# A change to a kernel

A Trainium2 kernel in Tile. Each change is traced through the code before it is run; then its result is given, and at the end why.

## The inputs

From the reference program:

~~~python
D_MODEL = 1024
BATCH = 1
SEQ = 128
DEPTH = 2
DEC_BATCH = 1
DEC_SEQ = 256
PAST_LEN = 128
GRID_W = 64
D_CONV = D_MODEL // 2
CONV_WIDTH = 31
HEAD_DIM = 64
N_HEADS_NA = D_MODEL // 128
D_NA = N_HEADS_NA * HEAD_DIM
WIN_H_MAX = 8
WIN_W = 16
QB_W = 16
KB_W = 2 * WIN_W
ROPE_BASE = 10000.0
Q_BLOCK = 128
D_GM = D_MODEL // 2
GM_CHUNK = 128
GM_GROUPS = 4
GM_CH = D_GM // GM_GROUPS
N_BRANCH = 3
D_IN = 2 * D_CONV + 3 * D_NA + 2 * D_GM + N_BRANCH * D_MODEL
N_EGROUPS = 4
EXP_PER_GROUP = 8
N_EXPERTS = N_EGROUPS * EXP_PER_GROUP
TOP_K = 2
D_EXPERT = D_MODEL // 8
ALPHA = (2 * DEPTH) ** 0.25
BETA = (8 * DEPTH) ** -0.25
LN_EPS = 1e-5
NEG_INF = -1e30
kernel_name = "hybrid_diffusion_conv_natten_gmlp_hmoe_step"
~~~

The reference program's inputs, by name, type and shape:

~~~text
x_prompt: float32 [1, 128, 1024]
x_sample: float32 [1, 256, 1024]
cache_na_k: float32 [1, 2, 128, 8, 64]
cache_na_v: float32 [1, 2, 128, 8, 64]
c: float32 [1, 1024]
c_ctx: float32 [1024]
w_ada: float32 [2, 1024, 6144]
b_ada: float32 [2, 6144]
w_in: float32 [2, 1024, 6656]
conv_dw: float32 [2, 31, 512]
conv_b: float32 [2, 512]
conv_ln_g: float32 [2, 512]
conv_ln_b: float32 [2, 512]
conv_pw: float32 [2, 512, 1024]
na_rpb: float32 [2, 8, 15, 31]
na_out: float32 [2, 512, 1024]
gm_ln_g: float32 [2, 512]
gm_ln_b: float32 [2, 512]
gm_ws: float32 [2, 4, 128, 128]
gm_bs: float32 [2, 4, 128]
gm_out: float32 [2, 512, 1024]
w_o: float32 [2, 1024, 1024]
ln1_g: float32 [2, 1024]
ln1_b: float32 [2, 1024]
rg_w: float32 [2, 1024, 4]
rg_b: float32 [2, 4]
re_w: float32 [2, 4, 1024, 8]
re_b: float32 [2, 4, 8]
moe_w1: float32 [2, 32, 1024, 128]
moe_w3: float32 [2, 32, 1024, 128]
moe_w2: float32 [2, 32, 128, 1024]
ln2_g: float32 [2, 1024]
ln2_b: float32 [2, 1024]
~~~

## The kernel

This version passes the check below. Parts that the changes do not touch are left out, as marked.

~~~python
import math
from contextlib import ExitStack
import numpy as np
import concourse.bass as bass
import concourse.tile as tile
from concourse import mybir
F32 = mybir.dt.float32
F32R = mybir.dt.float32r
BF16 = mybir.dt.bfloat16
I32 = mybir.dt.int32
U32 = mybir.dt.uint32
AF = mybir.ActivationFunctionType
ALU = mybir.AluOpType
AX = mybir.AxisListType
PSUM = bass.MemoryType.PSUM
DRAM = bass.MemoryType.DRAM
L = 2
D = 1024
NP, NS, T = 128, 256, 384
NT = 3
H = 8
NE = 32
CAP = 64
NPAIR = 16
ALPHA = math.sqrt(2.0)
EPS = 1e-5
NEG = -1e30
BIG = 1.0e5
GRID_W, WIN_W = 64, 16
NPIECE = 72
KTAP = 31
C_ID, C_ONE, C_PERM, C_COS, C_SIN, C_I64, C_TOK, C_I32, C_I4 = 0, 128, 256, 384, 640, 896, 1024, 1032, 1064
NCONST = 1068
Q_DW, Q_CB, Q_CG, Q_CBB, Q_RW, Q_RB = 0, 124, 128, 132, 136, 456
NPAR = 496
def make_consts():
# ... lines 37 to 40 left out
    d = p % 32
    src = np.where(d < 16, p + 16, p - 16)
    perm = np.zeros((128, 128), np.float32)
    perm[src, p] = 1.0
    c[:, C_PERM:C_PERM + 128] = perm
    t = np.arange(NS)
    pos = np.stack([t // GRID_W, t % GRID_W]).astype(np.float32)
    inv = (10000.0 ** (-np.arange(0, 32, 2, dtype=np.float32) / np.float32(32))).astype(np.float32)
    axis = (p % 64) // 32
    ang = (pos[axis] * inv[(p % 16)][:, None]).astype(np.float32)
    c[:, C_COS:C_COS + NS] = np.cos(ang)
    c[:, C_SIN:C_SIN + NS] = np.sin(ang) * np.where(d < 16, -1.0, 1.0)[:, None]
# ... lines 53 to 59 left out
    tri[:, 0:128] = (p[:, None] < p[None, :])
    return c, tri
class Kern:
    def __init__(self, ctx, tc, a):
        self.ctx, self.tc, self.nc, self.a = ctx, tc, tc.nc, a
        self.side = []
    def bank(self, tag, bufs=2):
        return self.psum.tile([128, 512], F32, tag=tag, name="ps_" + tag, bufs=bufs)
    def mm3(self, out, whi, wlo, xhi, xlo, first, last):
        mm = self.nc.tensor.matmul
        mm(out, whi, xhi, start=first, stop=False)
        mm(out, whi, xlo, start=False, stop=False)
        mm(out, wlo, xhi, start=False, stop=last)
    def act(self, out, in_, f, **k):
        return self.nc.scalar.activation(out, in_, f, **k)
    def split(self, hi, lo, x, scale=1.0):
        self.act(hi, x, AF.Copy, scale=scale)
        if scale == 1.0:
            self.nc.vector.tensor_tensor(lo, x, hi.bitcast(F32), op=ALU.subtract)
        else:
            self.nc.vector.scalar_tensor_tensor(lo, x, scale, hi.bitcast(F32), op0=ALU.mult, op1=ALU.subtract)
    def rstd(self, out, var):
        nc = self.nc
        t = self.sm.tile([128, 1], F32, tag="rs", name="rs", bufs=2)
        nc.gpsimd.tensor_scalar(t, var, EPS, None, op0=ALU.add)
        nc.gpsimd.tensor_tensor(out, t, self.mhalf, op=ALU.pow)
    def step_side(self):
        for g in list(self.side):
            try:
                next(g)
            except StopIteration:
                self.side.remove(g)
    def setup(self):
        nc, tc, ctx, a = self.nc, self.tc, self.ctx, self.a
        P = lambda name, **k: ctx.enter_context(tc.tile_pool(name=name, **k))
        self.cp = P("cp", bufs=1)
        self.sm = P("sm", bufs=2)
        self.rawp = P("rawp", bufs=3)
        self.hp = P("hp", bufs=3)
        self.wrp = P("wrp", bufs=3)
        self.psum = P("psum", bufs=2, space=PSUM)
        self.dp = P("dp", bufs=1, space=DRAM)
        self.con = self.cp.tile([128, NCONST], F32, name="con")
        nc.sync.dma_start(self.con, a["con"])
        cc = self.cp.tile([128, 16], F32, name="cc")
        nc.sync.dma_start(cc, a["cc"])
        self.bT = self.cp.tile([128, L, 48], F32, name="bT")
        nc.sync.dma_start(self.bT, a["badat"].rearrange("l p j -> p l j"))
        c = self.con
        self.ident = c[:, C_ID:C_ID + 128]
        self.one512 = c[:, C_ONE:C_ONE + 128]
        self.perm = c[:, C_PERM:C_PERM + 128]
        self.mhalf = self.cp.tile([128, 1], F32, name="mhalf")
        nc.gpsimd.memset(self.mhalf, -0.5)
        self.epst = self.cp.tile([128, 1], F32, name="epst")
        nc.gpsimd.memset(self.epst, EPS)
        tri = self.hp.tile([128, 256], F32, tag="H", name="tri32")
        nc.sync.dma_start(tri, a["tri"])
        self.tri = self.cp.tile([128, 128], BF16, name="tri")
        nc.vector.tensor_copy(self.tri, tri[:, 0:128])
        self.ones = self.cp.tile([128, 128], BF16, name="ones")
        nc.vector.tensor_copy(self.ones, tri[:, 128:256])
        self.cT = self.cp.tile([128, 8, 32], F32, name="cT")
        nc.gpsimd.memset(self.cT, 0.0)
        self.act(self.cT[:, :, 0:2], cc.rearrange("p (k s) -> p k s", s=2), AF.Silu)
        self.mT = [self.cp.tile([128, 48, 2], F32, name=f"mT{l}") for l in range(L)]
        self.t_d = self.dp.tile([T, D], F32, name="t_d")
        self.y_d = self.dp.tile([2 * T, D], F32, name="y_d")
        self.x_d = self.dp.tile([T, D], F32, name="x_d")
        self.m_d = [self.dp.tile([2, 2, 2048], F32, name=f"m_d{l}") for l in range(L)]
    def ada(self, l, g):
        nc, a = self.nc, self.a
        ps = self.bank("ms")
        for kp in range(4):
            w = self.rawp.tile([128, 4096], F32, tag="raw", name="ada_w")
            nc.sync.dma_start(w, a["wada"][(l * 3 + g) * 4 + kp])
            for k in range(2):
                for t in range(4):
                    nc.tensor.matmul(ps[32 * t:32 * t + 32, :], self.cT[:, 2 * kp + k, :],
                                     w[:, k * 2048 + t * 512:k * 2048 + t * 512 + 512],
                                     start=(kp == 0 and k == 0), stop=(kp == 3 and k == 1))
            yield
        sb = self.mix.tile([128, 512], F32, tag="tmp", name="adasb", bufs=3)
        self.act(sb, ps, AF.Copy)
        yield
        p2 = self.bank("ms")
        for j in range(4):
            nc.tensor.transpose(p2[:, j * 128:(j + 1) * 128], sb[:, j * 128:(j + 1) * 128], self.ident)
        mT = self.mT[l]
        nc.vector.tensor_tensor(
            mT[:, g * 16:(g + 1) * 16, :].rearrange("p (t j) s -> p j t s", j=4),
            p2.rearrange("p (j t r) -> p j t r", j=4, t=4)[:, :, :, 0:2],
            self.bT[:, l, g * 16:(g + 1) * 16].rearrange("p (t j) -> p j t", j=4)
            .unsqueeze(3).to_broadcast([128, 4, 4, 2]),
            op=ALU.add)
        if g == 0:
            nc.vector.tensor_scalar(mT[:, 8:16, :], mT[:, 8:16, :], 1.0, None, op0=ALU.add)
        else:
            br = self.mix.tile([128, 512], F32, tag="tmp", name="adabr", bufs=3)
            nc.sync.dma_start(br, a["badar"][l * 2 + g - 1])
            nc.vector.tensor_tensor(sb, sb, br, op=ALU.add)
            for t in range(4):
                nc.gpsimd.dma_start(self.m_d[l][g - 1, :, t * 512:(t + 1) * 512], sb[32 * t:32 * t + 2, :])
        yield
    def run(self, gen):
        for _ in gen:
            pass
    def start_stream(self, l):
        self.chunks = {}
        self.prepped = {}
    def fetch(self, l, n):
        w = self.rawp.tile([128, 4096], F32, tag="raw", name="w_raw")
        self.nc.sync.dma_start(w, self.a["wst"][l * (NPIECE // 4) + n])
        self.chunks[l, n] = w
    def prep(self, l, n):
        if n >= NPIECE or (l, n) in self.prepped:
            return
        if (l, n // 4) not in self.chunks:
            self.fetch(l, n // 4)
        raw = self.chunks[l, n // 4][:, (n % 4) * 1024:(n % 4 + 1) * 1024]
        w = self.wrp.tile([128, 2, 1024], F32R, tag="wr", name="wr")
        self.split(w[:, 0, :], w[:, 1, :], raw)
        self.prepped[l, n] = w
    def make_hT(self, l, x):
        nc = self.nc
        hi = self.hp.tile([128, 8, T], F32R, tag="H", name="hThi")
        lo = self.hp.tile([128, 8, T], F32R, tag="H", name="hTlo")
        mT = self.mT[l]
        for d in range(8):
            ps = self.bank(("sc", "tp")[d % 2])
            for i in range(NT):
                nc.tensor.transpose(ps[:, i * 128:(i + 1) * 128], x[:, i, d * 128:(d + 1) * 128], self.ident)
            h = self.mix.tile([128, T], F32, tag="tmp", name="htmp", bufs=3)
            nc.vector.tensor_scalar(h[:, 0:128], ps[:, 0:128], mT[:, 8 + d, 1:2], mT[:, d, 1:2],
                                    op0=ALU.mult, op1=ALU.add)
            nc.vector.tensor_scalar(h[:, 128:T], ps[:, 128:T], mT[:, 8 + d, 0:1], mT[:, d, 0:1],
                                    op0=ALU.mult, op1=ALU.add)
            self.split(hi[:, d, :], lo[:, d, :], h)
        self.hhi, self.hlo = hi, lo
    def mm_ws(self, w, nk, ndb, rhi, rlo):
        wv = w.rearrange("p z (k c) -> p z k c", k=nk)
        out = []
        for b in range(ndb):
            ps = self.bank("mm")
            for k in range(nk):
                self.mm3(ps[:, :T], wv[:, 0, k, b * 128:(b + 1) * 128], wv[:, 1, k, b * 128:(b + 1) * 128],
                         rhi[:, k, :], rlo[:, k, :], k == 0, k == nk - 1)
            out.append(ps)
        return out
    def mm_ts(self, w, kh, ps, xhi, xlo):
        wv = w.rearrange("p z (k c) -> p z k c", k=4)
        for i in range(NT):
            o = ps[i][:, 0:256]
            for k in range(4):
                kk = kh * 4 + k
                st, en = kh == 0 and k == 0, kh == 1 and k == 3
                mm = self.nc.tensor.matmul
                s = slice(i * 128, (i + 1) * 128)
                mm(o, xhi[:, kk, s], wv[:, 0, k, :], start=st, stop=False)
                mm(o, xhi[:, kk, s], wv[:, 1, k, :], start=False, stop=False)
                mm(o, xlo[:, kk, s], wv[:, 0, k, :], start=False, stop=en)
    def conv(self, l):
        nc = self.nc
        par = self.par
        W = 399
        for d in range(4):
            acc = self.mix.tile([128, W], F32, tag="cacc", name="cacc", bufs=1)
# ... lines 227 to 245 left out
        sq = self.B.tile([128, 4, T], F32, tag="B", name="csq")
# ... lines 247 to 251 left out
        rs = self.mix.tile([128, T], F32, tag="tmp", name="crs", bufs=3)
# ... lines 253 to 255 left out
        hb = self.sm.tile([128, 8], F32, tag="chb", name="chb", bufs=1)
        nc.vector.tensor_scalar(hb, par[:, Q_CG:Q_CG + 8], 0.5, None, op0=ALU.mult)
        hi = self.B.tile([128, 4, T], F32R, tag="B", name="cvhi")
        lo = self.B.tile([128, 4, T], F32R, tag="B", name="cvlo")
        for d in range(4):
            v = y[:, d, :T]
            nc.vector.tensor_tensor(v, v, rs, op=ALU.mult)
            th = self.mix.tile([128, T], F32, tag="tmp", name="cth", bufs=3)
# ... lines 264 to 270 left out
    def gmlp(self, l):
        nc, a = self.nc, self.a
        gw = self.B.tile([128, 1536], F32, tag="B", name="gmw")
        nc.sync.dma_start(gw[:, 0:512], a["wsT"][l])
        nc.sync.dma_start(gw[:, 512:1024], a["bs"][l:l + 1, :].to_broadcast([128, 512]))
        gb = self.B.tile([128, 1024], F32, tag="B", name="gmgb")
        nc.sync.dma_start(gb, a["gmgb"][l:l + 1, :].to_broadcast([128, 1024]))
        u, v = self.u, self.gv
        self.act(u, u, AF.Gelu_apprx_tanh)
        self.act(v, v, AF.Gelu_apprx_tanh)
        yield
        st = self.sm.tile([128, NT, 6], F32, tag="gst", name="gst", bufs=1)
        mv = self.sm.tile([128, NT, 2], F32, tag="gmv", name="gmv", bufs=1)
        rs = self.sm.tile([128, NT], F32, tag="grs", name="grs", bufs=1)
# ... lines 285 to 295 left out
        hi = self.B.tile([128, 4, T], F32R, tag="B", name="gmhi")
        lo = self.B.tile([128, 4, T], F32R, tag="B", name="gmlo")
        for g in range(4):
# ... lines 299 to 302 left out
            t = self.mix.tile([128, T], F32, tag="tmp", name="gmt", bufs=3)
# ... lines 304 to 311 left out
    def attn(self, l, j):
# ... lines 313 to 316 left out
        bias = self.B.tile([128, 2, 2, T], F32, tag="B", name="bias")
        nc.sync.dma_start(bias, a["bias"][l * 4 + j])
        cv = mix.tile([128, 128], F32, tag="cv", name="cv", bufs=2)
        nc.sync.dma_start(cv, a["ctxv"][l * 4 + j])
        rp = self.bank("ms")
        nc.tensor.matmul(rp[:, 0:256], self.perm, q[:, 128:T], start=True, stop=True)
        nc.tensor.matmul(rp[:, 256:512], self.perm, k[:, 128:T], start=True, stop=True)
        cos, sin = self.con[:, C_COS:C_COS + NS], self.con[:, C_SIN:C_SIN + NS]
        t1 = mix.tile([128, 512], F32, tag="tmp", name="rt", bufs=3)
# ... lines 326 to 337 left out
        kn = mix.tile([128, 128], F32, tag="kn", name="kn", bufs=2)
        self.act(kn, pk[:, 0:128], AF.Copy)
        nc.gpsimd.dma_start(a["newk"][l][:, j * 128:(j + 1) * 128], kn)
        pp = mix.tile([128, 2, 128], F32, tag="pp", name="pp", bufs=1)
        mxp = sm.tile([128, 2], F32, tag="mxp", name="mxp")
        sep = sm.tile([128, 2], F32, tag="sep", name="sep")
# ... lines 344 to 351 left out
        S = []
        for qt in range(2):
            s2 = mix.tile([128, 2, T], F32, tag="s2", name="s2", bufs=2)
            mx = sm.tile([128, 2], F32, tag="mx", name="mx")
            se = sm.tile([128, 2], F32, tag="se", name="se")
# ... lines 357 to 365 left out
            for h in range(2):
                nc.vector.tensor_scalar(s2[:, h, :], s2[:, h, :], se[:, h:h + 1], None, op0=ALU.mult)
            S.append(s2)
            yield
        pT = [mix.tile([128, 3, 256], F32, tag="pT", name="pT", bufs=2) for _ in range(2)]
        ppT = mix.tile([128, 2, 128], F32, tag="ppT", name="ppT", bufs=1)
# ... lines 372 to 375 left out
                    nc.tensor.transpose(tp[:, kt * 128:(kt + 1) * 128], S[qt][:, h, kt * 128:(kt + 1) * 128], self.ident)
                if qt == 0:
                    nc.tensor.transpose(tp[:, T:512], pp[:, h, :], self.ident)
                o = pT[h][:, :, qt * 128:(qt + 1) * 128]
                i_ = tp[:, :T].rearrange("p (k q) -> p k q", k=3)
                self.act(o, i_, AF.Copy)
                if qt == 0:
                    nc.vector.tensor_copy(ppT[:, h, :], tp[:, T:512])
            yield
        o = self.bank("sc")
        for kt in range(3):
            for h in range(2):
                b = slice(h * 64, h * 64 + 64)
                hc = slice(j * 128 + h * 64, j * 128 + h * 64 + 64)
                lt = v[:, 1 + kt, hc] if kt < 2 else cv[:, h * 64:h * 64 + 64]
                nc.tensor.matmul(o[b, 128:T], lt, pT[h][:, kt, :], start=kt == 0, stop=kt == 2)
        for h in range(2):
            b = slice(h * 64, h * 64 + 64)
            hc = slice(j * 128 + h * 64, j * 128 + h * 64 + 64)
            nc.tensor.matmul(o[b, 0:128], v[:, 0, hc], ppT[:, h, :], start=True, stop=True)
        self.split(atthi[:, j, :], attlo[:, j, :], o[:, :T])
        yield
    def mixer(self, l):
        nc, tc, a = self.nc, self.tc, self.a
        T_ = AF.Tanh
        st = self.state = {}
        Bt = lambda name, dt=F32, shape=(4, T): self.B.tile([128, *shape], dt, tag="B", name=name)
        tmp = lambda name: self.mix.tile([128, T], F32, tag="tmp", name=name, bufs=3)
        self.pad = Bt("pad", shape=(4, 429))
        nc.gpsimd.memset(self.pad, 0.0)
        acc = {}
        gates = {}
        ada_q = []
        if l == 0:
            ada_q = [(0, 1), (0, 2), (1, 0)]
        else:
            ada_q = [(1, 1), (1, 2)]
        seq = []
        for d in range(4):
            seq += [("a", d), ("b", d)]
        seq += [("gu", d) for d in range(4)]
        seq += [("gv", n) for n in range(4)]
        seq += [("v", n) for n in range(4)]
        for j in range(4):
            seq += [("q", j), ("k", j), ("z", 0, 2 * j), ("z", 0, 2 * j + 1), ("p", 0, j)]
        for br in (1, 2):
            for j in range(4):
                seq += [("z", br, 2 * j), ("z", br, 2 * j + 1), ("p", br, j)]
        seq[-4], seq[-3], seq[-2] = seq[-3], seq[-2], seq[-4]
        seq += [("o", n) for n in range(8)]
        assert len(seq) == NPIECE
        self.qk = {}
        self.merged = None
        for n, it in enumerate(seq):
            kind = it[0]
            for m in range(n, min(n + 3, NPIECE)):
                self.prep(l, m)
            if n % 4 == 2:
                for c in range(n // 4 + 1, min(n // 4 + 3, NPIECE // 4)):
                    if (l, c) not in self.chunks:
                        self.fetch(l, c)
            if n >= 8 and ada_q and n % 9 == 8:
                self.side.append(self.ada(*ada_q.pop(0)))
            self.step_side()
            w = self.prepped.pop((l, n))
            if kind in ("a", "b", "gu", "q", "k", "z"):
                ps, = self.mm_ws(w, 8, 1, self.hhi, self.hlo)
                ps = ps[:, :T]
            if kind == "a":
                acc["a"] = tmp("ga")
                self.act(acc["a"], ps, AF.Copy)
            elif kind == "b":
                d = it[1]
                th = tmp("gth")
                self.act(th, ps, T_, scale=0.5)
                nc.vector.scalar_tensor_tensor(self.pad[:, d, 15:143], th[:, 0:128], 1.0, acc["a"][:, 0:128],
                                               op0=ALU.add, op1=ALU.mult)
                nc.vector.scalar_tensor_tensor(self.pad[:, d, 158:414], th[:, 128:T], 1.0, acc["a"][:, 128:T],
                                               op0=ALU.add, op1=ALU.mult)
                if d == 0:
                    self.convgen = self.conv(l)
                    self.side.append(self.convgen)
            elif kind == "gu":
                if it[1] == 0:
                    self.u = Bt("u")
                self.act(self.u[:, it[1], :], ps, AF.Copy)
            elif kind in ("gv", "v"):
                ch, kh = it[1] // 2, it[1] % 2
                if it[1] == 0:
                    t = Bt("gv_" if kind == "gv" else "v_", shape=(NT, 512))
                    if kind == "gv":
                        self.gv = t
                    else:
                        self.v = t
                if kh == 0:
# ... lines 471 to 476 left out
                if it[1] == 3:
                    if kind == "gv":
                        self.side.append(self.gmlp(l))
                    else:
                        nc.gpsimd.dma_start(a["newv"][l], self.v[:, 0, :])
                        self.atthi, self.attlo = Bt("atthi", F32R), Bt("attlo", F32R)
            elif kind == "q":
                j = it[1]
                q = self.mix.tile([128, T], F32, tag="q", name="q", bufs=2)
                self.act(q, ps, AF.Copy, scale=0.125)
                k = self.mix.tile([128, 512], F32, tag="k", name="k", bufs=2)
                nc.sync.dma_start(k[:, T:512], a["ctxk"][l * 4 + j])
                self.qk[j] = (q, k)
            elif kind == "k":
                j = it[1]
                self.act(self.qk[j][1][:, 0:T], ps, AF.Copy)
                self.side.append(self.attn(l, j))
            elif kind == "z":
                if it[1] == 2 and it[2] >= 4:
                    if it[2] == 4:
                        acc["g"] = Bt("lastg")
                    g = acc["g"][:, it[2] - 4, :]
                else:
                    g = self.mix.tile([128, T], F32, tag="gate", name="gate", bufs=2)
                self.act(g, ps, T_, scale=0.5)
                gates[it[1], it[2]] = g
            elif kind == "p":
                br, j = it[1], it[2]
                if j == 0:
                    want = ("br_gm", "br_conv", None)[br]
                    if want:
                        while not hasattr(self, want):
                            self.step_side()
                    else:
                        while self.side:
                            self.step_side()
                    self.cur = (lambda: self.br_gm, lambda: self.br_conv, lambda: (self.atthi, self.attlo))[br]()
                    if br == 0:
                        self.merged = self.hp.tile([128, 8, T], F32, tag="H", name="merged")
                pss = self.mm_ws(w, 4, 2, *self.cur)
                for b in range(2):
                    d = 2 * j + b
                    g, m = gates.pop((br, d)), self.merged[:, d, :]
                    if br == 0:
                        nc.vector.scalar_tensor_tensor(m, g, 1.0, pss[b][:, :T], op0=ALU.add, op1=ALU.mult)
# ... lines 522 to 524 left out
                    if br == 2:
                        if d == 4:
                            self.mhi = self.hp.tile([128, 8, T], F32R, tag="H", name="mhi")
                            self.mlo = self.hp.tile([128, 8, T], F32R, tag="H", name="mlo")
                        for dd in range(0 if d == 4 else d, d + 1 if d >= 4 else 0):
                            self.split(self.mhi[:, dd, :], self.mlo[:, dd, :], self.merged[:, dd, :], scale=0.5)
                if br == 2 and j == 3:
                    while self.side:
                        self.step_side()
                    del self.br_gm, self.br_conv
# ... lines 535 to 544 left out
    def open_mix(self, l):
        self.pools = ExitStack()
        P = lambda name, **k: self.pools.enter_context(self.tc.tile_pool(name=f"{name}{l}", **k))
        self.B = P("B", bufs=8, reuse_waits="tile")
        self.mix = P("mix", bufs=2, reuse_waits="tile")
    def open_moe(self, l):
# ... lines 551 to 553 left out
        P = lambda name, **k: self.pools.enter_context(self.tc.tile_pool(name=f"{name}{l}", **k))
        self.row = P("row", bufs=8, reuse_waits="tile")
        self.mo = P("mo", bufs=2, reuse_waits="tile")
        R = lambda name: self.row.tile([128, 1024], F32, tag="row", name="row")
        rows = self.rows = {}
        md = self.m_d[l]
        def load(name, src):
            t = R(name)
            nc.sync.dma_start(t, src.to_broadcast([128, 1024]))
            rows[name] = t
            return t
        for s in range(2):
            load(("g1", s), md[0, s:s + 1, 0:1024])
        g = load("lg", a["ln"][l * 4:l * 4 + 1, :])
        b = load("lb", a["ln"][l * 4 + 1:l * 4 + 2, :])
        for s in range(2):
# ... lines 570 to 572 left out
            t = self.mo.tile([128, 1024], F32, tag="t", name="rtmp", bufs=2)
# ... lines 574 to 577 left out
        self.st1 = self.sm.tile([128, NT, 4, 6], F32, tag="st1", name="st1", bufs=1)
    def ln1_part(self, l, cc, ps):
        nc, a = self.nc, self.a
        cs = slice(cc * 256, (cc + 1) * 256)
        xs = self.mo.tile([128, NT, 256], F32, tag="xs", name="xs", bufs=2)
        src = a["x"] if l == 0 else self.x_d
        nc.sync.dma_start(xs, src[:, cs].rearrange("(i p) c -> p i c", p=128))
        if self.r is None:
            self.r = self.hp.tile([128, NT, D], F32, tag="H", name="r1")
# ... lines 587 to 592 left out
    def ln1_tile(self, l, i):
        nc = self.nc
        sm = self.sm
        mv = sm.tile([128, 2], F32, tag="mv1", name="mv1")
        rs = sm.tile([128, 1], F32, tag="rs1", name="rs1")
# ... lines 598 to 602 left out
        t = self.mo.tile([128, D], F32, tag="t", name="t", bufs=2)
# ... lines 604 to 607 left out
    def route_tile(self, l, i, t):
        nc, sm, mo = self.nc, self.sm, self.mo
        par = self.par
        if i == 0:
            self.E = [mo.tile([128, 3, NE], F32, tag=f"E{k}", name=f"E{k}", bufs=1) for k in range(NT)]
            self.Eb = [mo.tile([128, NE], BF16, tag=f"Eb{k}", name=f"Eb{k}", bufs=1) for k in range(NT)]
            self.RO = [mo.tile([128, 2, 128], F32, tag=f"RO{k}", name=f"RO{k}", bufs=1) for k in range(NT)]
            self.V = [mo.tile([128, 2, NE], F32, tag=f"V{k}", name=f"V{k}", bufs=1) for k in range(NT)]
            self.W = mo.tile([128, NT, 2], F32, tag="W", name="W", bufs=1)
            self.rank = mo.tile([128, NT, 2], F32, tag="rank", name="rank", bufs=1)
        tT = mo.tile([128, 8, 128], F32, tag="xT", name="tT", bufs=2)
# ... lines 619 to 631 left out
        S = lambda name, n, dt=F32: sm.tile([128, n], dt, tag=name, name=name, bufs=2)
# ... lines 633 to 659 left out
        E = self.E[i]
# ... lines 661 to 675 left out
        for c in range(2):
            nc.vector.tensor_scalar(self.RO[i][:, c, :], self.con[:, C_I64:C_I64 + 128], self.rank[:, i, c:c + 1], None,
                                    op0=ALU.is_equal)
            nc.vector.tensor_scalar(self.V[i][:, c, :], E[:, c, :], self.con[:, C_TOK + 3 * c + i:C_TOK + 3 * c + i + 1], None,
                                    op0=ALU.mult)
    def slots(self):
        nc, mo = self.nc, self.mo
        pc = self.bank("ms")
        for i in range(NT):
            nc.tensor.matmul(pc[:, 0:NE], self.ones, self.Eb[i], start=i == 0, stop=i == NT - 1)
        self.most = mo.tile([128, 1], I32, tag="most", name="most", bufs=1)
        nc.vector.tensor_reduce(self.most, pc[:, 0:NE], axis=AX.X, op=ALU.max)
        ps = self.bank("ms")
        for i in range(NT):
            for c in range(2):
                nc.tensor.matmul(ps[:, 0:NE], self.RO[i][:, c, :], self.V[i][:, c, :],
                                 start=(i == 0 and c == 0), stop=(i == NT - 1 and c == 1))
        val = mo.tile([128, NPAIR], F32, tag="val", name="val", bufs=1)
        pv = ps[:, 0:NE].rearrange("p (j two) -> p j two", two=2)
        nc.vector.tensor_copy(val[0:64, :], pv[0:64, :, 0])
        nc.vector.tensor_copy(val[64:128, :], pv[64:128, :, 1])
        c2 = mo.tile([128, NPAIR], F32, tag="c2", name="c2", bufs=1)
        z = mo.tile([128, NPAIR], F32, tag="z", name="z", bufs=1)
        nc.vector.tensor_scalar(c2, val, 1024.0, -1024.0, op0=ALU.is_ge, op1=ALU.mult)
        nc.vector.tensor_scalar(z, val, 0.5, BIG, op0=ALU.is_lt, op1=ALU.mult)
        nc.vector.scalar_tensor_tensor(val, val, -1.0, c2, op0=ALU.add, op1=ALU.add)
        nc.vector.tensor_tensor(val, val, z, op=ALU.add)
        self.src = mo.tile([128, NPAIR], I32, tag="src", name="src", bufs=1)
        self.dst = mo.tile([128, NPAIR], I32, tag="dst", name="dst", bufs=1)
        nc.vector.tensor_copy(self.src, val)
        nc.vector.scalar_tensor_tensor(self.dst, c2, -384.0 / 1024.0, val, op0=ALU.mult, op1=ALU.add)
    def fetch_moe(self, l, j):
        w = self.rawp.tile([128, 4096], F32, tag="raw", name="w13")
        self.nc.sync.dma_start(w, self.a["w13"][l * NPAIR + j])
        w2 = self.wrp.tile([128, 2048], F32, tag="wr", name="w2")
        self.nc.sync.dma_start(w2, self.a["w2"][l * NPAIR + j])
        self.mw[j] = (w, w2)
    def experts(self, l):
        nc, mo, tc = self.nc, self.mo, self.tc
        xg = [mo.tile([128, D], F32, tag=f"xg{k}", name=f"xg{k}", bufs=1) for k in range(3)]
        for k in range(3):
            nc.gpsimd.memset(xg[k], 0.0)
        scat = []
        def gather(j):
            nc.gpsimd.indirect_dma_start(
                out=xg[j % 3], out_offset=None, in_=self.t_d,
                in_offset=bass.IndirectOffsetOnAxis(ap=self.src[:, j:j + 1], axis=0),
                bounds_check=T - 1, oob_is_err=False)
        def tr(j):
            xT = mo.tile([128, 8, 128], F32, tag="xT", name="xT", bufs=2)
            for z in range(2):
                ps = self.bank("tp")
                for d in range(4):
                    dd = z * 4 + d
                    nc.tensor.transpose(ps[:, d * 128:(d + 1) * 128], xg[j % 3][:, dd * 128:(dd + 1) * 128], self.ident)
                o = xT[:, z * 4:z * 4 + 4, :].rearrange("p d t -> p (d t)")
                if z == 0:
                    self.act(o, ps, AF.Copy)
                else:
                    nc.vector.tensor_copy(o, ps)
            return xT
        def up(j, xT):
            w = self.mw[j][0].rearrange("p (e k c) -> p e k c", e=2, k=8)
            ps = self.bank("mm")
            for k in range(8):
                for e in range(2):
                    nc.tensor.matmul(ps[e * 64:(e + 1) * 64, 0:256], xT[:, k, e * 64:(e + 1) * 64], w[:, e, k, :],
                                     start=k == 0, stop=k == 7)
            hid = mo.tile([128, 128], F32, tag="hid", name="hid", bufs=2)
            self.act(hid, ps[:, 0:128], AF.Silu)
            nc.vector.tensor_tensor(hid, hid, ps[:, 128:256], op=ALU.mult)
            return hid
        def down(j, hid):
            w2 = self.mw[j][1].rearrange("p (e c) -> p e c", e=2)
            pt = self.bank("ms")
            nc.tensor.transpose(pt[:, 0:128], hid, self.ident)
            hT = mo.tile([128, 128], F32, tag="hidT", name="hidT", bufs=2)
            nc.vector.tensor_copy(hT, pt[:, 0:128])
            return hT, w2
        def down2(j, hT, w2):
            ys = mo.tile([128, D], F32, tag="ys", name="ys", bufs=2)
            for z in range(2):
                po = self.bank("sc")
                for e in range(2):
                    nc.tensor.matmul(po[e * 64:(e + 1) * 64, :], hT[:, e * 64:(e + 1) * 64],
                                     w2[:, e, z * 512:(z + 1) * 512], start=True, stop=True)
                if z == 0:
                    self.act(ys[:, 0:512], po, AF.Copy)
                else:
                    nc.vector.tensor_copy(ys[:, 512:1024], po)
            ins = nc.gpsimd.indirect_dma_start(
                out=self.y_d, out_offset=bass.IndirectOffsetOnAxis(ap=self.dst[:, j:j + 1], axis=0),
                in_=ys, in_offset=None, bounds_check=2 * T - 1, oob_is_err=False)
            for o in scat:
                tc.declare_no_dep(ins.ins, o.ins, reason="rows of other slots")
            scat.append(ins)
        for j in range(3):
            gather(j)
        xT = {0: tr(0)}
        hid = {}
        for j in range(NPAIR + 1):
            if j > 0:
                hT, w2 = down(j - 1, hid.pop(j - 1))
            if j + 1 < NPAIR:
                xT[j + 1] = tr(j + 1)
            if j + 3 < NPAIR and j >= 0:
                pass
            if j < NPAIR:
                if j not in self.mw:
                    self.fetch_moe(l, j)
                hid[j] = up(j, xT.pop(j))
                if 3 <= j + 3 < NPAIR:
                    gather(j + 3)
            if j > 0:
                down2(j - 1, hT, w2)
    def overflow(self, l):
        nc, a, mo, tc = self.nc, self.a, self.mo, self.tc
        most = nc.values_load(self.most[0:1, 0:1], min_val=0, max_val=T)
        with tc.If(most > CAP):
            ix = mo.tile([128, NT, NE], I32, tag="ix", name="ix", bufs=1)
            for i in range(NT):
                ov = mo.tile([128, 2], F32, tag="ov", name="ov", bufs=1)
                nc.vector.tensor_scalar(ov, self.rank[:, i, :], float(CAP), None, op0=ALU.is_ge)
                p0 = mo.tile([128, NE], F32, tag="ovp", name="p0", bufs=2)
                p1 = mo.tile([128, NE], F32, tag="ovp", name="p1", bufs=2)
                tok = self.con[:, C_TOK + i:C_TOK + i + 1]
                nc.vector.tensor_scalar(p0, self.E[i][:, 0, :], tok, ov[:, 0:1], op0=ALU.mult, op1=ALU.mult)
                nc.vector.tensor_scalar(p1, self.E[i][:, 1, :], tok, ov[:, 1:2], op0=ALU.mult, op1=ALU.mult)
                nc.vector.scalar_tensor_tensor(p0, p1, 1.0, p0, op0=ALU.mult, op1=ALU.add)
                nc.vector.tensor_scalar(p1, p1, 0.5, float(T), op0=ALU.is_ge, op1=ALU.mult)
                nc.vector.scalar_tensor_tensor(p1, p0, -1.0, p1, op0=ALU.add, op1=ALU.add)
                nc.vector.tensor_scalar(p0, p0, 0.5, BIG, op0=ALU.is_lt, op1=ALU.mult)
                nc.vector.tensor_tensor(ix[:, i, :], p0, p1, op=ALU.add)
            tT = []
            for i in range(NT):
                t = mo.tile([128, D], F32, tag="t", name="tov", bufs=2)
                nc.sync.dma_start(t, self.t_d[i * 128:(i + 1) * 128, :])
                o = mo.tile([128, 8, 128], F32, tag=("xT", "xT", "ys")[i], name=f"tTov{i}", bufs=2)
                for d in range(8):
                    ps = self.bank("tp")
                    nc.tensor.transpose(ps[:, 0:128], t[:, d * 128:(d + 1) * 128], self.ident)
                    nc.vector.tensor_copy(o[:, d, :], ps[:, 0:128])
                tT.append(o)
            with tc.For_i(0, NPAIR, 1) as it:
                ixc = mo.tile([128, NT, 2], I32, tag="ixc", name="ixc", bufs=1)
                nc.vector.tensor_copy(ixc, ix[:, :, bass.ds(it * 2, 2)])
                for e in range(2):
                    wa, wb, w2 = [mo.tile([128, D], F32, tag=f"xg{k}", name=f"wov{k}", bufs=1) for k in range(3)]
                    w13 = a["w13"][bass.ds(it + l * NPAIR, 1)].rearrange("o p c -> p (o c)")
                    nc.sync.dma_start(wa, w13[:, e * 2048:e * 2048 + 1024])
                    nc.sync.dma_start(wb, w13[:, e * 2048 + 1024:e * 2048 + 2048])
                    nc.sync.dma_start(w2, a["w2"][bass.ds(it + l * NPAIR, 1)].rearrange("o p c -> p (o c)")[:, e * D:(e + 1) * D])
                    for i in range(NT):
                        ps = self.bank("mm")
# ... lines 830 to 833 left out
                        hid = mo.tile([128, 128], F32, tag="hid", name="hidov", bufs=2)
# ... lines 835 to 838 left out
                        hT = mo.tile([128, 128], F32, tag="hidT", name="hTov", bufs=2)
                        nc.vector.tensor_copy(hT, pt[:, 0:128])
                        yo = mo.tile([128, D], F32, tag="t", name="yov", bufs=2)
# ... lines 842 to 848 left out
    def ln2(self, l):
        nc, a, sm, mo = self.nc, self.a, self.sm, self.mo
        x2 = self.hp.tile([128, NT, D], F32, tag="H", name="x2")
        for i in range(NT):
            s = 1 if i == 0 else 0
            y0 = mo.tile([128, D], F32, tag="t", name="y0", bufs=2)
            y1 = mo.tile([128, D], F32, tag="ys", name="y1", bufs=2)
            nc.sync.dma_start(y0, self.y_d[i * 128:(i + 1) * 128, :])
            nc.sync.dma_start(y1, self.y_d[T + i * 128:T + (i + 1) * 128, :])
            r = x2[:, i, :]
            self.act(y0, y0, AF.Copy, scale=self.W[:, i, 0:1])
# ... lines 860 to 862 left out
            st = sm.tile([128, 2, 6], F32, tag="st2", name="st2")
            mv = sm.tile([128, 2], F32, tag="mv2", name="mv2")
            rs = sm.tile([128, 1], F32, tag="rs2", name="rs2")
            for z in range(2):
                nc.vector.bn_stats(st[:, z, :], r[:, z * 512:(z + 1) * 512])
            nc.vector.bn_aggr(mv, st)
            self.rstd(rs, mv[:, 1:2])
            nc.vector.tensor_scalar(r, r, mv[:, 0:1], rs, op0=ALU.subtract, op1=ALU.mult)
            nc.vector.tensor_tensor(r, r, self.rows["l2g"], op=ALU.mult)
            nc.vector.tensor_tensor(r, r, self.rows["l2b"], op=ALU.add)
            if l == L - 1:
                nc.sync.dma_start(a["y"][i * 128:(i + 1) * 128, :], r)
            else:
                nc.gpsimd.dma_start(self.x_d[i * 128:(i + 1) * 128, :], r)
        return x2
    def moe(self, l):
        nc, a = self.nc, self.a
        self.slots()
        md = self.m_d[l]
        def load(name, src):
            t = self.row.tile([128, 1024], F32, tag="row", name="row")
            nc.sync.dma_start(t, src.to_broadcast([128, 1024]))
            self.rows[name] = t
        for i in range(NT):
            nc.vector.tensor_tensor(self.r[:, i, :], self.r[:, i, :], self.rows["lg"], op=ALU.mult)
            nc.vector.tensor_tensor(self.r[:, i, :], self.r[:, i, :], self.rows["lb"], op=ALU.add)
        self.mw = {}
        self.experts(l)
        self.overflow(l)
        for s in range(2):
            load(("g2", s), md[1, s:s + 1, 1024:2048])
        load("l2g", a["ln"][l * 4 + 2:l * 4 + 3, :])
        load("l2b", a["ln"][l * 4 + 3:l * 4 + 4, :])
        return self.ln2(l)
    def body(self):
        nc, a = self.nc, self.a
        self.setup()
        self.start_stream(0)
        x = self.hp.tile([128, NT, D], F32, tag="H", name="x0")
        nc.sync.dma_start(x, a["x"].rearrange("(i p) c -> p i c", p=128))
        for l in range(L):
            self.par = self.cp.tile([128, NPAR], F32, tag="par", name="par", bufs=1)
            nc.sync.dma_start(self.par, a["par"][l])
            self.open_mix(l)
            if l == 0:
                self.run(self.ada(0, 0))
            self.make_hT(l, x)
            self.mixer(l)
            x = self.moe(l)
            self.pools.close()
def layout(inp):
    f = np.float32
    A = {k: np.asarray(v) for k, v in inp.items()}
    o = {}
    o["x"] = np.concatenate([A["x_prompt"].reshape(NP, D), A["x_sample"].reshape(NS, D)], 0)
    c2 = np.stack([A["c"].reshape(D), A["c_ctx"].reshape(D)], 0)
    o["cc"] = np.ascontiguousarray(c2.reshape(2, 8, 128).transpose(2, 1, 0)).reshape(128, 16)
    o["con"], o["tri"] = make_consts()
    o["wada"] = np.ascontiguousarray(
        A["w_ada"].reshape(L, 4, 2, 128, 3, 2048).transpose(0, 4, 1, 3, 2, 5)).reshape(L * 12, 128, 4096)
    b = A["b_ada"]
    br = np.zeros((L, 2, 128, 512), f)
    for g in (1, 2):
        for t in range(4):
            for s in range(2):
                br[:, g - 1, 32 * t + s, :] = b[:, g * 2048 + t * 512:g * 2048 + (t + 1) * 512]
    o["badar"] = br.reshape(L * 2, 128, 512)
    par = np.zeros((L, 128, NPAR), f)
    o["badat"] = b.reshape(L, 48, 128).transpose(0, 2, 1)
    par[:, :, Q_DW:Q_DW + 124] = A["conv_dw"].reshape(L, KTAP, 4, 128).transpose(0, 3, 2, 1).reshape(L, 128, 124)
# ... lines 933 to 942 left out
    o["par"] = par
    wst = np.empty((L, NPIECE, 128, 1024), f)
    for l in range(L):
        W = A["w_in"][l]
        n = 0
        def ws(c0, M=W, nk=8, cols=128):
            nonlocal n
            wst[l, n] = M[:, c0:c0 + cols].reshape(nk, 128, cols).transpose(1, 0, 2).reshape(128, 1024)
            n += 1
        def ts(M, c0):
            nonlocal n
            for ch in range(2):
                for kh in range(2):
                    blk = M[kh * 512:(kh + 1) * 512, c0 + ch * 256:c0 + (ch + 1) * 256]
                    wst[l, n] = blk.reshape(4, 128, 256).transpose(1, 0, 2).reshape(128, 1024)
                    n += 1
        def proj(M, j):
            ws(j * 256, M, 4, 256)
# ... lines 961 to 975 left out
        for br_ in (1, 2):
            for j in range(4):
                ws(gz[br_] + 2 * j * 128)
                ws(gz[br_] + (2 * j + 1) * 128)
                proj(pj[br_], j)
        wst[l, n - 4:n - 1] = wst[l, [n - 3, n - 2, n - 4]]
        ts(A["w_o"][l], 0)
        ts(A["w_o"][l], 512)
        assert n == NPIECE
    o["wst"] = np.ascontiguousarray(
        wst.reshape(L, NPIECE // 4, 4, 128, 1024).transpose(0, 1, 3, 2, 4)).reshape(L * NPIECE // 4, 128, 4096)
    r, cidx = np.arange(NS) // GRID_W, np.arange(NS) % GRID_W
    cs = np.clip(cidx - WIN_W // 2, 0, GRID_W - WIN_W)
# ... lines 989 to 1003 left out
    o["ln"] = np.stack([A["ln1_g"], A["ln1_b"], A["ln2_g"], A["ln2_b"]], 1).reshape(L * 4, D)
    w13 = np.concatenate([A["moe_w1"], A["moe_w3"]], 3)
    o["w13"] = np.ascontiguousarray(
        w13.reshape(L, NPAIR, 2, 8, 128, 256).transpose(0, 1, 4, 2, 3, 5)).reshape(L * NPAIR, 128, 4096)
    o["w2"] = np.ascontiguousarray(
        A["moe_w2"].reshape(L, NPAIR, 2, 128, D).transpose(0, 1, 3, 2, 4)).reshape(L * NPAIR, 128, 2048)
    return {k: np.ascontiguousarray(v) for k, v in o.items()}
def build(nc, arrays):
    a = {}
    for k, v in arrays.items():
        a[k] = nc.dram_tensor(f"in_{k}", v.shape, F32, kind="ExternalInput").ap()
    a["y"] = nc.dram_tensor("out_y", [T, D], F32, kind="ExternalOutput").ap()
    a["newk"] = nc.dram_tensor("out_k", [L, NP, 512], F32, kind="ExternalOutput").ap()
    a["newv"] = nc.dram_tensor("out_v", [L, NP, 512], F32, kind="ExternalOutput").ap()
    with tile.TileContext(nc) as tc, ExitStack() as ctx:
        k = Kern(ctx, tc, a)
        ctx.enter_context(tc.manual_schedule())
        k.body()
def kernel(**inputs):
    import concourse.bacc as bacc
    from concourse.bass_utils import run_bass_kernel_spmd
    arrays = layout(inputs)
    nc = bacc.Bacc("TRN2", target_bir_lowering=False, num_devices=1)
    build(nc, arrays)
    r = run_bass_kernel_spmd(nc, [{f"in_{k}": v for k, v in arrays.items()}], core_ids=[0])
    g = r.results[0]
    y = g["out_y"]
    return (y[:NP].reshape(1, NP, D), y[NP:].reshape(1, NS, D),
            g["out_k"].reshape(1, L, NP, H, 64), g["out_v"].reshape(1, L, NP, H, 64))
~~~

## The check

Each version is built for the chip and then run in the instruction-level simulator with its race detector on. The run must end, and the outputs must be finite and agree with the reference within bounds. A version can fail by a data race, a semaphore race, a deadlock, NaN or inf, wrong values, a read of memory that it has not written, or a refusal by the build. The simulator fills memory that was never written with NaN and refuses most reads of bytes that still belong to an earlier tile. Tile gives a tile its slot at its first write; tiles of one tag take their slots in the order in which the code first writes them, while other ready work may be reordered; a deadlock over slots is found when the kernel is built. The race detector takes semaphore waits and drains, with what follows from them, as order. Queue order serves between TensorE's matmuls and transposes, except in the row-tile case below; on another engine it does not order a compute instruction's write after an earlier compute instruction's read, whatever the distance. It also counts as data races, when nothing orders them, two engines on one PSUM bank and 32-partition quadrant, reads included; two matmuls from different row tiles of one tiling mode into one bank and quadrant; and two Pool instructions in which different Q7 cores both read or both write the same 16 partitions, the cores being counted from each operand's start partition. A wait on an engine's compute instruction covers its earlier compute instructions. Most reads of SBUF or PSUM bytes last written under another tensor's name are refused, padding included.

## Change 1, to the kernel above

~~~diff
--- before.py
+++ after.py
@@ -131,13 +131,13 @@
         nc, a = self.nc, self.a
         ps = self.bank("ms")
         for kp in range(4):
-            w = self.rawp.tile([128, 4096], F32, tag="raw", name="ada_w")
-            nc.sync.dma_start(w, a["wada"][(l * 3 + g) * 4 + kp])
+            w = self.get(("a", l, g, kp))
             for k in range(2):
                 for t in range(4):
                     nc.tensor.matmul(ps[32 * t:32 * t + 32, :], self.cT[:, 2 * kp + k, :],
                                      w[:, k * 2048 + t * 512:k * 2048 + t * 512 + 512],
                                      start=(kp == 0 and k == 0), stop=(kp == 3 and k == 1))
+            self.done(("a", l, g, kp))
             yield
         sb = self.mix.tile([128, 512], F32, tag="tmp", name="adasb", bufs=3)
         self.act(sb, ps, AF.Copy)
@@ -164,22 +164,49 @@
     def run(self, gen):
         for _ in gen:
             pass
-    def start_stream(self, l):
-        self.chunks = {}
+    NRAW = 3
+    def start_stream(self):
+        o = [("a", 0, 0, kp) for kp in range(4)]
+        for l in range(L):
+            ada = [("a", l, g, kp) for g in (1, 2) for kp in range(4)]
+            if l + 1 < L:
+                ada += [("a", l + 1, 0, kp) for kp in range(4)]
+            for n in range(NPIECE // 4):
+                o.append(("w", l, n))
+                if n >= 1 and ada:
+                    o.append(ada.pop(0))
+            o += [("e", l, j) for j in range(NPAIR)]
+        self.order = o
+        self.pos = {k: i for i, k in enumerate(o)}
+        self.loaded = {}
+        self.nload = 0
+        self.ndone = 0
         self.prepped = {}
-    def fetch(self, l, n):
-        w = self.rawp.tile([128, 4096], F32, tag="raw", name="w_raw")
-        self.nc.sync.dma_start(w, self.a["wst"][l * (NPIECE // 4) + n])
-        self.chunks[l, n] = w
+    def load_to(self, n):
+        while self.nload < min(n, len(self.order)):
+            k = self.order[self.nload]
+            w = self.rawp.tile([128, 4096], F32, tag="raw", name="w_raw")
+            src = {"a": lambda: self.a["wada"][(k[1] * 3 + k[2]) * 4 + k[3]],
+                   "w": lambda: self.a["wst"][k[1] * (NPIECE // 4) + k[2]],
+                   "e": lambda: self.a["w13"][k[1] * NPAIR + k[2]]}[k[0]]()
+            self.nc.sync.dma_start(w, src)
+            self.loaded[k] = w
+            self.nload += 1
+    def get(self, k):
+        self.load_to(self.pos[k] + 1)
+        return self.loaded[k]
+    def done(self, k):
+        self.ndone += 1
+        self.load_to(self.ndone + self.NRAW)
     def prep(self, l, n):
         if n >= NPIECE or (l, n) in self.prepped:
             return
-        if (l, n // 4) not in self.chunks:
-            self.fetch(l, n // 4)
-        raw = self.chunks[l, n // 4][:, (n % 4) * 1024:(n % 4 + 1) * 1024]
+        raw = self.get(("w", l, n // 4))[:, (n % 4) * 1024:(n % 4 + 1) * 1024]
         w = self.wrp.tile([128, 2, 1024], F32R, tag="wr", name="wr")
         self.split(w[:, 0, :], w[:, 1, :], raw)
         self.prepped[l, n] = w
+        if n % 4 == 3:
+            self.done(("w", l, n // 4))
     def make_hT(self, l, x):
         nc = self.nc
         hi = self.hp.tile([128, 8, T], F32R, tag="H", name="hThi")
@@ -405,6 +432,7 @@
         nc.gpsimd.memset(self.pad, 0.0)
         acc = {}
         gates = {}
+        self.adagen = None
         ada_q = []
         if l == 0:
             ada_q = [(0, 1), (0, 2), (1, 0)]
@@ -430,12 +458,16 @@
             kind = it[0]
             for m in range(n, min(n + 3, NPIECE)):
                 self.prep(l, m)
-            if n % 4 == 2:
-                for c in range(n // 4 + 1, min(n // 4 + 3, NPIECE // 4)):
-                    if (l, c) not in self.chunks:
-                        self.fetch(l, c)
-            if n >= 8 and ada_q and n % 9 == 8:
-                self.side.append(self.ada(*ada_q.pop(0)))
+            if n >= 5 and n % 4 == 1 and (self.adagen or ada_q):
+                if self.adagen is None:
+                    self.adagen = self.ada(*ada_q.pop(0))
+                try:
+                    next(self.adagen)
+                    if self.adagen.gi_frame.f_locals.get("kp") == 3:
+                        self.side.append(self.adagen)
+                        self.adagen = None
+                except StopIteration:
+                    self.adagen = None
             self.step_side()
             w = self.prepped.pop((l, n))
             if kind in ("a", "b", "gu", "q", "k", "z"):
@@ -705,8 +737,7 @@
         nc.vector.tensor_copy(self.src, val)
         nc.vector.scalar_tensor_tensor(self.dst, c2, -384.0 / 1024.0, val, op0=ALU.mult, op1=ALU.add)
     def fetch_moe(self, l, j):
-        w = self.rawp.tile([128, 4096], F32, tag="raw", name="w13")
-        self.nc.sync.dma_start(w, self.a["w13"][l * NPAIR + j])
+        w = self.get(("e", l, j))
         w2 = self.wrp.tile([128, 2048], F32, tag="wr", name="w2")
         self.nc.sync.dma_start(w2, self.a["w2"][l * NPAIR + j])
         self.mw[j] = (w, w2)
@@ -784,6 +815,7 @@
                 if j not in self.mw:
                     self.fetch_moe(l, j)
                 hid[j] = up(j, xT.pop(j))
+                self.done(("e", l, j))
                 if 3 <= j + 3 < NPAIR:
                     gather(j + 3)
             if j > 0:
@@ -897,7 +929,8 @@
     def body(self):
         nc, a = self.nc, self.a
         self.setup()
-        self.start_stream(0)
+        self.start_stream()
+        self.load_to(3)
         x = self.hp.tile([128, NT, D], F32, tag="H", name="x0")
         nc.sync.dma_start(x, a["x"].rearrange("(i p) c -> p i c", p=128))
         for l in range(L):
~~~

### Trace

1. Hunks in order.
 - `ada`: the `rawp` load becomes `self.get(("a", l, g, kp))`, and `done` follows the eight matmuls. PSUM tag `ms` is unchanged.
 - `start_stream`, `load_to`, `get`, `done`: one list `order` for all [128,4096] loads, tag `raw`, 3 slots.
 - `prep`: reads through `get`; `done` after the fourth quarter.
 - `mixer`: chunk prefetch removed; ada is stepped at n%4==1, n>=5, and joins `side` after kp 3.
 - `fetch_moe` and `experts`: w13 through `get`, `done` after `up`.
 - `body`: `start_stream()` and `load_to(3)` before x is loaded.

2. Does `order` name the same sources? For ("a",l,g,kp) the source is `wada[(l*3+g)*4+kp]`, as removed. For "w" it is `wst[l*18+n]`, with NPIECE//4 = 18. For "e" it is `w13[l*16+j]`. All are [128,4096] F32, so shapes agree. Layer 0 has 12 ada keys placed after w1..w12; layer 1 has 8 after w1..w8. Every key is unique, so `pos` is well defined.

3. Setup trips. `load_to(3)` writes a000, a001, a002 into three slots. `run(ada(0,0))`: kp=0 gets a000, issues its matmuls, then `done` gives ndone=1 and `load_to(4)` loads a003 into the slot just read. kp=1 loads w0 and kp=2 loads w1. kp=3 gives ndone=4 and loads index 6, a010. At no point is a fourth tile requested before the oldest one's last reader has been written.

4. Can `get` force a load past an unfinished tile? Pieces n, n+1, n+2 are prepared at iteration n. n=0 prepares 0, 1, 2 from w0. n=1 prepares 3 and finishes w0 (ndone=5, load index 7 = w2). n=2 first reads w1 (index 5), already loaded. n=5 prepares 7 and finishes w1 (ndone=6, load index 8 = a011); then the ada step reads a010 (index 6), and its `done` gives ndone=7 and loads w3 (index 9). n=6 reads w2 (index 7). Position and ndone agree.

5. Middle and last trips. Chunk c finishes at n=4c+1, and the ada key placed after it is consumed in that same iteration, after the preps. c=12 gives n=49 for a103. From n=53 only chunks are consumed; w17 finishes at n=69 with piece 71, and e0, e1, e2 are then all loaded. Layer 1 consumes its eight keys at n=5..33. The list and the consumption match one for one.

6. Does the generator hand over at the right trip? Four `next` calls at n=5, 9, 13, 17 each stop at the yield inside the kp loop; after the fourth, `f_locals.get("kp")` is 3. The generator goes to `side` and `step_side` runs its `sb` copy in that same n. The next ones run n=21..33 and 37..49. A suspended generator has a live `gi_frame`, so the attribute exists. No `next` at these sites reaches StopIteration.

7. Experts. `fetch_moe` gets e_j at index equal to ndone. After `up(j)`, `done` loads e_{j+3}; e13, e14, e15 of layer 0 load w(1,0), w(1,1) and a110. In layer 1 the end is clipped by `min(n, len(self.order))`. The last reads of e_j are the matmuls in `up`, written before `done`.

8. Could the SP queue block in a cycle? A raw load on `nc.sync` waits for readers earlier in the code: the matmuls of `ada` or `up`, or the splits of `prep`. The w2 load queued behind e_{j+3} waits for older readers of tag `wr`. Every such wait points backward in the code, so these loads form no cycle.

9. Do the loads prefetched across `with tc.If(most > CAP)` matter? Three raw tiles are written before it and read in the next mixer. `overflow` allocates from `mo` and never from `rawp`, so those slots are not overwritten there. Tile generates the DMA waits of the later readers.

10. Are ada's results in time? g=1 and g=2 of layer 0 write `m_d[0]` just after n=17 and n=33. g=0 of layer 1 writes `mT[1]` at about n=50, before `make_hT(1, x)`. `while self.side` at br 2 starts at piece 54, the first ("p",2,0), after all ada keys are gone. At br 0 the loop on `hasattr` may drain `side`, but a loading ada is not in it, so its reads cannot run ahead of the list.

11. The `ms` bank of `ada` now stays open for about 12 pieces (5..17, 21..33, 37..49) instead of about 4. The tag has two buffers. Does another user need both at once? `attn` opens `rp` from `ms` at about n=22, 27, 32, 37. Slots come from a free pool, so a released `rp` slot serves the next one while ada holds the other. In the old code ada(1,0) was open at n=26..30 while attn 1 ran its first steps from n=27, so that particular overlap is not new. `conv` and `gmlp`, however, and the gv/v accumulators, have their bank lines left out; whether one of them holds two `ms` banks inside the longer window cannot be seen. This remains an open deadlock risk, not a finding.

12. Accumulation over the long window: each `start` matmul writes 32 partitions at 32t. The Trainium skill's PSUM page limits the clearing to the written bank and quadrants, so four groups in one bank do not disturb each other, and another live tile has another bank.

13. Tag `tmp`, three buffers: `sb` is live over one yield and `adabr` beside it, as before; only the iteration moves, to n=17/18, 33/34 and 49/50. At those n no `ga` tile is live, since a/b pieces end at n=7. The conv and gmlp lines share the tag, and some of them are left out.

14. Weighing. Load order and consumption order agree on every printed trip, and each slot is refilled only after its last reader is written. The riskiest new access is the refill of a raw slot, closed by `self.load_to(self.ndone + self.NRAW)` coming after that reader. The residual doubt is a slot deadlock on `ms` through left-out lines. The forecast is a pass.

Verdict before the run: it passes the check (chance of passing: 75 in 100).

### Result

The version passed the check.

## Why change 1 passed

A near version deadlocked:

~~~text
DeadlockException: Deadlock detected!
Tile w_raw_1227 (needed by I-1228, InstDMACopy from kernel.py::190) is waiting for a slot of tag 'raw' of pool 'rawp' (bufs=3); all of that tag's slots are held by w_raw_1016, w_raw_1176, w_raw_942.
Tile ps_sc_1381 (needed by I-1382, InstMatmult from kernel.py::380) is waiting for a slot of tag 'sc' of pool 'psum' (bufs=2); all of that tag's slots are held by ps_sc_1323, ps_sc_1326.
If the tiles on a line above must be live at the same time, raise bufs= for their tag or give some of them another tag.
  line 1051, in kernel: build(nc, arrays)
  line 1042, in build: with tile.TileContext(nc) as tc, ExitStack() as ctx:
~~~

From that version to this one:

~~~diff
--- before.py
+++ after.py
@@ -138,4 +138,5 @@
                                      w[:, k * 2048 + t * 512:k * 2048 + t * 512 + 512],
                                      start=(kp == 0 and k == 0), stop=(kp == 3 and k == 1))
+            self.done(("a", l, g, kp))
             yield
         sb = self.mix.tile([128, 512], F32, tag="tmp", name="adasb", bufs=3)
@@ -164,5 +165,5 @@
         for _ in gen:
             pass
-    AHEAD = 3
+    NRAW = 3
     def start_stream(self):
         o = [("a", 0, 0, kp) for kp in range(4)]
@@ -180,4 +181,5 @@
         self.loaded = {}
         self.nload = 0
+        self.ndone = 0
         self.prepped = {}
     def load_to(self, n):
@@ -192,6 +194,9 @@
             self.nload += 1
     def get(self, k):
-        self.load_to(self.pos[k] + 1 + self.AHEAD)
+        self.load_to(self.pos[k] + 1)
         return self.loaded[k]
+    def done(self, k):
+        self.ndone += 1
+        self.load_to(self.ndone + self.NRAW)
     def prep(self, l, n):
         if n >= NPIECE or (l, n) in self.prepped:
@@ -201,4 +206,6 @@
         self.split(w[:, 0, :], w[:, 1, :], raw)
         self.prepped[l, n] = w
+        if n % 4 == 3:
+            self.done(("w", l, n // 4))
     def make_hT(self, l, x):
         nc = self.nc
@@ -809,4 +816,5 @@
                     self.fetch_moe(l, j)
                 hid[j] = up(j, xT.pop(j))
+                self.done(("e", l, j))
                 if 3 <= j + 3 < NPAIR:
                     gather(j + 3)
@@ -923,4 +931,5 @@
         self.setup()
         self.start_stream()
+        self.load_to(3)
         x = self.hp.tile([128, NT, D], F32, tag="H", name="x0")
         nc.sync.dma_start(x, a["x"].rearrange("(i p) c -> p i c", p=128))
~~~

The place most easily broken is the order of a raw refill against the last reader of the slot it needs: tag `raw` has three slots. Here `get` loads only to `self.pos[k] + 1`, and `done` calls `self.load_to(self.ndone + self.NRAW)` after the last reader is issued: the ada matmuls, the split of the fourth quarter in `prep`, or `up`. When load i+3 is written in the code, all readers of tile i stand before it, so its wait points backward.

The near version loaded to `self.pos[k] + 1 + self.AHEAD` with AHEAD = 3. A `get` at position p therefore wrote loads through p+3, four tiles with p itself, before any read of p; for a weight chunk, the splits of three more quarters came later still. The message shows this state: w_raw_1227 waits while w_raw_1016, w_raw_1176 and w_raw_942 hold all three slots. Likely the stalled `nc.sync` load kept later loads on that queue from issuing, and compute waiting on those kept a reader of a held raw tile from running. ps_sc_1381, waiting behind ps_sc_1323 and ps_sc_1326, would be another part of that knot, but the message does not print the links. The deciding rule, that a tile needs a free slot at its first write, comes from the check's text and the message.

The trace in hindsight. The forecast was right. Steps 3 to 5 decided it: recounted, w2 is index 7, a011 index 8, w3 index 9, and each refill follows its slot's last reader. Step 8 rules out a queue cycle for these loads, since each wait points backward; in the near version the load at p+3 waited for readers written after it.

Step 13 is false in one detail: "`adabr` beside it" at "49/50". ada(1,0) has g == 0 there, and `adabr` is allocated only in the else branch, so no such tile exists at that trip.

Step 11 (`ms` held about 12 pieces) rested on left-out lines, and step 13 left the `tmp` tiles uncounted. The pass settles both doubts for the build's slot check. Behaviour on a chip was not run.

To carry over. When loads are prefetched through a shared pool of N slots, check that the load needing tile i's slot is written after tile i's last reader; a lookahead of N counted from the tile about to be read asks for one slot too many.
